# Second-stage transposes of the per-layer vector rows into the score banks, their load wait and their eviction

A Trainium2 kernel in raw Bass, reviewed for correctness before it was run.

## The reference

~~~python
import math
import jax, jax.numpy as jnp
from jax import lax
import numpy as np
D_MODEL = 1024
BATCH = 1
SEQ = 256
DEPTH = 2
MLA_HEADS = 8
MLA_NOPE = 64
MLA_ROPE = 32
MLA_V = 64
MLA_Q_RANK = 384
MLA_KV_RANK = 256
DIFF_HEADS = 4
DIFF_HD = 64
DIFF_VD = 2 * DIFF_HD
CONV_CH = 512
CONV_K = 31
D_FF = 2816
FFN_CONV_K = 3
ROPE_THETA = 10000.0
Q_BLOCK = 128
NORM_EPS = 1e-6
N_BRANCH = 3
N_MOD = 6
DIFF_Q_COLS = DIFF_HEADS * 2 * DIFF_HD
DIFF_V_COLS = DIFF_HEADS * DIFF_VD
CONV_COLS = 2 * CONV_CH
GATE_COLS = N_BRANCH * D_MODEL
IN_SIZES = (MLA_Q_RANK, MLA_KV_RANK, MLA_ROPE, DIFF_Q_COLS, DIFF_Q_COLS, DIFF_V_COLS, CONV_COLS, GATE_COLS)
IN_COLS = sum(IN_SIZES)
kernel_name = 'hybrid_mla_diffattn_conformer_convffn_adaln'
def rms_norm(x, g):
    xf = x.astype(jnp.float32)
    y = xf * lax.rsqrt(jnp.mean(xf * xf, axis=-1, keepdims=True) + NORM_EPS)
    return (y * g.astype(jnp.float32)).astype(x.dtype)
def layer_norm(x, g, b):
    xf = x.astype(jnp.float32)
    mu = jnp.mean(xf, axis=-1, keepdims=True)
    xc = xf - mu
    var = jnp.mean(xc * xc, axis=-1, keepdims=True)
    return (xc * lax.rsqrt(var + NORM_EPS) * g.astype(jnp.float32) + b.astype(jnp.float32)).astype(x.dtype)
def rope_tables(positions, dim):
    inv = 1.0 / (ROPE_THETA ** (jnp.arange(0, dim, 2, dtype=jnp.float32) / dim))
    ang = positions.astype(jnp.float32)[..., None] * inv
    return jnp.cos(ang), jnp.sin(ang)
def apply_rope(x, cos, sin):
    shape = (cos.shape[0],) + (1,) * (x.ndim - 3) + cos.shape[1:]
    cs = cos.reshape(shape)
    sn = sin.reshape(shape)
    xf = x.astype(jnp.float32)
    x1, x2 = jnp.split(xf, 2, axis=-1)
    return jnp.concatenate([x1 * cs - x2 * sn, x2 * cs + x1 * sn], axis=-1).astype(x.dtype)
def causal_dwconv(x, w, b):
    k = w.shape[0]
    y = lax.conv_general_dilated(x, w[:, None, :].astype(x.dtype), window_strides=(1,), padding=[(k - 1, 0)],
                                 dimension_numbers=('NWC', 'WIO', 'NWC'), feature_group_count=x.shape[-1])
    return y + b.astype(x.dtype)
def causal_block_attention(q, k, v, scale, combine):
    bsz, g, m, s, dk = q.shape
    nb = s // Q_BLOCK
    qb = q.reshape(bsz, g, m, nb, Q_BLOCK, dk).transpose(3, 0, 1, 2, 4, 5)
    kpos = jnp.arange(s)
    def body(args):
        qi, i = args
        sc = jnp.einsum('bgmtd,bgmsd->bgmts', qi, k).astype(jnp.float32) * scale
        qpos = i * Q_BLOCK + jnp.arange(Q_BLOCK)
        mask = kpos[None, :] <= qpos[:, None]
        sc = jnp.where(mask, sc, jnp.finfo(jnp.float32).min)
        p = jax.nn.softmax(sc, axis=-1)
        w = combine(p).astype(v.dtype)
        return jnp.einsum('bgts,bgsd->bgtd', w, v)
    out = lax.map(body, (qb, jnp.arange(nb)))
    return out.transpose(1, 2, 0, 3, 4).reshape(bsz, g, s, v.shape[-1])
def token_mixer(h, cos_r, sin_r, cos_d, sin_d, lambda_init, w_in, q_norm_g, w_uq, kv_norm_g, w_ukv, w_out_mla,
                diff_lambda, diff_subln_g, w_out_diff, conv_dw_w, conv_dw_b, conv_ln_g, conv_ln_b, w_out_conv, w_o):
    bsz, s, _ = h.shape
    proj = h @ w_in
    q_lat, kv_lat, k_rope, dq, dk, dv, conv_in, gate_in = jnp.split(
        proj, np.cumsum(IN_SIZES)[:-1].tolist(), axis=-1)
    q = rms_norm(q_lat, q_norm_g) @ w_uq
    q = q.reshape(bsz, s, MLA_HEADS, MLA_NOPE + MLA_ROPE).transpose(0, 2, 1, 3)
    q_nope, q_pe = q[..., :MLA_NOPE], q[..., MLA_NOPE:]
    q_pe = apply_rope(q_pe, cos_r, sin_r)
    kv = rms_norm(kv_lat, kv_norm_g) @ w_ukv
    kv = kv.reshape(bsz, s, MLA_HEADS, MLA_NOPE + MLA_V).transpose(0, 2, 1, 3)
    k_nope, v_a = kv[..., :MLA_NOPE], kv[..., MLA_NOPE:]
    k_pe = apply_rope(k_rope[:, None], cos_r, sin_r)
    qa = jnp.concatenate([q_nope, q_pe], axis=-1)[:, :, None]
    ka = jnp.concatenate([k_nope, jnp.broadcast_to(k_pe, (bsz, MLA_HEADS, s, MLA_ROPE))], axis=-1)[:, :, None]
    o_a = causal_block_attention(qa, ka, v_a, 1.0 / math.sqrt(MLA_NOPE + MLA_ROPE), lambda p: p[:, :, 0])
    y_a = o_a.transpose(0, 2, 1, 3).reshape(bsz, s, MLA_HEADS * MLA_V) @ w_out_mla
    qd = apply_rope(dq.reshape(bsz, s, DIFF_HEADS, 2, DIFF_HD).transpose(0, 2, 3, 1, 4), cos_d, sin_d)
    kd = apply_rope(dk.reshape(bsz, s, DIFF_HEADS, 2, DIFF_HD).transpose(0, 2, 3, 1, 4), cos_d, sin_d)
    vd = dv.reshape(bsz, s, DIFF_HEADS, DIFF_VD).transpose(0, 2, 1, 3)
    dl = diff_lambda.astype(jnp.float32)
    lam = jnp.exp(jnp.sum(dl[0] * dl[1])) - jnp.exp(jnp.sum(dl[2] * dl[3])) + lambda_init
    o_b = causal_block_attention(qd, kd, vd, 1.0 / math.sqrt(DIFF_HD),
                                 lambda p: p[:, :, 0] - lam * p[:, :, 1])
    o_b = rms_norm(o_b, diff_subln_g) * (1.0 - lambda_init)
    y_b = o_b.transpose(0, 2, 1, 3).reshape(bsz, s, DIFF_HEADS * DIFF_VD) @ w_out_diff
    a, g = jnp.split(conv_in, 2, axis=-1)
    u = a * jax.nn.sigmoid(g)
    u = causal_dwconv(u, conv_dw_w, conv_dw_b)
    u = jax.nn.silu(layer_norm(u, conv_ln_g, conv_ln_b))
    y_c = u @ w_out_conv
    gates = jax.nn.sigmoid(gate_in).reshape(bsz, s, N_BRANCH, D_MODEL)
    merged = gates[:, :, 0] * y_a + gates[:, :, 1] * y_b + gates[:, :, 2] * y_c
    return merged @ w_o
def conv_gated_mlp(h, w_up, ffn_conv_w, ffn_conv_b, w_down):
    u = causal_dwconv(h @ w_up, ffn_conv_w, ffn_conv_b)
    a, b = jnp.split(u, 2, axis=-1)
    return (jax.nn.silu(a) * b) @ w_down
def setup_inputs(seed: int = 0) -> dict:
    key = jax.random.key(seed)
    ks = jax.random.split(key, 32)
    f32 = jnp.float32
    L, D = DEPTH, D_MODEL
    def dense(k, shape, fan_in, gain=1.0):
        return jax.random.normal(k, shape, f32) * (gain * fan_in ** -0.5)
    def gain_vec(k, shape):
        return 1.0 + 0.05 * jax.random.normal(k, shape, f32)
    def bias(k, shape):
        return 0.01 * jax.random.normal(k, shape, f32)
    x = jax.random.normal(ks[0], (BATCH, SEQ, D), f32)
    c = jax.random.normal(ks[1], (BATCH, D), f32)
    positions = (jnp.arange(SEQ, dtype=jnp.int32)[None, :]
                 + jax.random.randint(ks[2], (BATCH, 1), 0, 1024, dtype=jnp.int32))
    return {
        'x': x,
        'c': c,
        'positions': positions,
        'ada_w': dense(ks[3], (L, D, N_MOD * D), D, 0.5),
        'ada_b': bias(ks[4], (L, N_MOD * D)),
        'norm1_g': gain_vec(ks[5], (L, D)),
        'w_in': dense(ks[6], (L, D, IN_COLS), D),
        'q_norm_g': gain_vec(ks[7], (L, MLA_Q_RANK)),
        'w_uq': dense(ks[8], (L, MLA_Q_RANK, MLA_HEADS * (MLA_NOPE + MLA_ROPE)), MLA_Q_RANK),
        'kv_norm_g': gain_vec(ks[9], (L, MLA_KV_RANK)),
        'w_ukv': dense(ks[10], (L, MLA_KV_RANK, MLA_HEADS * (MLA_NOPE + MLA_V)), MLA_KV_RANK),
        'w_out_mla': dense(ks[11], (L, MLA_HEADS * MLA_V, D), MLA_HEADS * MLA_V),
        'diff_lambda': 0.1 * jax.random.normal(ks[12], (L, 4, DIFF_HD), f32),
        'diff_subln_g': gain_vec(ks[13], (L, DIFF_VD)),
        'w_out_diff': dense(ks[14], (L, DIFF_HEADS * DIFF_VD, D), DIFF_HEADS * DIFF_VD),
        'conv_dw_w': dense(ks[15], (L, CONV_K, CONV_CH), CONV_K),
        'conv_dw_b': bias(ks[16], (L, CONV_CH)),
        'conv_ln_g': gain_vec(ks[17], (L, CONV_CH)),
        'conv_ln_b': bias(ks[18], (L, CONV_CH)),
        'w_out_conv': dense(ks[19], (L, CONV_CH, D), CONV_CH),
        'w_o': dense(ks[20], (L, D, D), D),
        'norm2_g': gain_vec(ks[21], (L, D)),
        'w_up': dense(ks[22], (L, D, 2 * D_FF), D),
        'ffn_conv_w': dense(ks[23], (L, FFN_CONV_K, 2 * D_FF), FFN_CONV_K),
        'ffn_conv_b': bias(ks[24], (L, 2 * D_FF)),
        'w_down': dense(ks[25], (L, D_FF, D), D_FF),
        'final_g': gain_vec(ks[26], (D,)),
    }
def reference(x, c, positions, ada_w, ada_b, norm1_g, w_in, q_norm_g, w_uq, kv_norm_g, w_ukv, w_out_mla,
              diff_lambda, diff_subln_g, w_out_diff, conv_dw_w, conv_dw_b, conv_ln_g, conv_ln_b, w_out_conv, w_o,
              norm2_g, w_up, ffn_conv_w, ffn_conv_b, w_down, final_g):
    cos_r, sin_r = rope_tables(positions, MLA_ROPE)
    cos_d, sin_d = rope_tables(positions, DIFF_HD)
    cos_r, sin_r, cos_d, sin_d = (t.astype(x.dtype) for t in (cos_r, sin_r, cos_d, sin_d))
    c_act = jax.nn.silu(c)
    for l in range(DEPTH):
        lambda_init = 0.8 - 0.6 * math.exp(-0.3 * l)
        mod = (c_act @ ada_w[l] + ada_b[l])[:, None, :]
        sh1, sc1, gt1, sh2, sc2, gt2 = jnp.split(mod, N_MOD, axis=-1)
        h = rms_norm(x, norm1_g[l]) * (1.0 + sc1) + sh1
        x = x + gt1 * token_mixer(h, cos_r, sin_r, cos_d, sin_d, lambda_init, w_in[l], q_norm_g[l], w_uq[l],
                                  kv_norm_g[l], w_ukv[l], w_out_mla[l], diff_lambda[l], diff_subln_g[l],
                                  w_out_diff[l], conv_dw_w[l], conv_dw_b[l], conv_ln_g[l], conv_ln_b[l],
                                  w_out_conv[l], w_o[l])
        h = rms_norm(x, norm2_g[l]) * (1.0 + sc2) + sh2
        x = x + gt2 * conv_gated_mlp(h, w_up[l], ffn_conv_w[l], ffn_conv_b[l], w_down[l])
    return rms_norm(x, final_g)
_drawn_inputs = setup_inputs
def setup_inputs(seed=0):
    import zlib
    import numpy as np
    out = dict(_drawn_inputs(seed))
    spreads = {}
    factors = {'ada_b': 3.662,
     'norm1_g': 3.902,
     'q_norm_g': 8.0,
     'kv_norm_g': 8.0,
     'diff_lambda': 6.994,
     'diff_subln_g': 6.115,
     'conv_dw_b': 8.0,
     'conv_ln_g': 6.705,
     'conv_ln_b': 8.0,
     'ffn_conv_b': 8.0}
    for name, (base, spread) in spreads.items():
        noise = np.random.default_rng([zlib.crc32(name.encode()), seed]).standard_normal(out[name].shape)
        drawn = base * np.exp(spread * noise) if base else spread * noise
        out[name] = __import__('jax').numpy.asarray(drawn.astype(out[name].dtype))
    for name, factor in factors.items():
        out[name] = (out[name] * factor).astype(out[name].dtype)
    return out
~~~

## The kernel before

This version failed with a data race:

~~~text
PsumBankConflict: PSUM bank conflict (core 0): PE WRITE(SC0) and the earlier PE WRITE(SC0) both use PSUM bank 2, partitions 0-31, and nothing orders them: the earlier instruction is PE instruction #224 and engine PE is only synchronized with PE instructions through #171. PSUM collision: two Tensor Engine matmuls from different row tiles (stationary operands at SBUF partitions 64 and 0, tiling mode 64x128) write the same PSUM bank quadrant (partitions 0-127 and 0-127) without ordering. The PE array runs different row tiles of one tiling mode concurrently; on trn2 this is NRT error 1004 (PSUM_COLLISION) at 4 or more fp32 columns per matmul and silently wrong sums at 1-2 columns. Order the two with a semaphore wait, or put them on different banks. (neuron-cc's scheduler fences such pairs, in a pass concourse does not run; Tile serializes the accesses to each PSUM bank.)
Prior Instruction I-4337 :  PE Matmult out=[dt.float32@SC0_set:[[512, 128], [1, 62]]] in=[dt.float32@cst_set+16832:[[262, 62], [1, 62]], dt.float32@rows_set+73728:[[1152, 62], [1, 128]]] start_tensor_calc=True stop_tensor_calc=True is_transpose=True tile_size=(64, 128) tile_position=(64, 0) 
Current Instruction I-4340 :  PE Matmult out=[dt.float32@SC0_set+384:[[512, 128], [1, 44]]] in=[dt.float32@cst_set:[[262, 44], [1, 44]], dt.float32@rows_set+384:[[1152, 44], [1, 128]]] start_tensor_calc=True stop_tensor_calc=True is_transpose=True tile_size=(64, 128) tile_position=(0, 0)  update:S[vec_rest_turned]++1
~~~

Parts that the change does not touch are left out, as marked.

~~~python
import math
from contextlib import ExitStack
import concourse.bass as bass
import numpy as np
from concourse import mybir
F32 = mybir.dt.float32
F32R = mybir.dt.float32r
BF16 = mybir.dt.bfloat16
I32 = mybir.dt.int32
ALU = mybir.AluOpType
ACT = mybir.ActivationFunctionType
AX = mybir.AxisListType
P = 128
LAYERS, D, T = 2, 1024, 256
DT = D // P
HEADS_M, NOPE, ROPE, QR, KVR = 8, 64, 32, 384, 256
QT, KVT = QR // P, KVR // P
HEADS_D, HD = 4, 64
CONV_CH, TAPS = 512, 31
CT = CONV_CH // P
FF, FTAPS = 2816, 3
FT = FF // P
EPS = 1e-6
SCALE_M = 1.0 / math.sqrt(NOPE + ROPE)
SCALE_D = 1.0 / math.sqrt(HD)
MASKED = -1e30
COL_K_ROPE = QR + KVR
COL_DQ = COL_K_ROPE + 2 * ROPE
COL_DK = COL_DQ + 2 * HEADS_D * HD
COL_DV = COL_DK + 2 * HEADS_D * HD
COL_CONV_A = COL_DV + 2 * HEADS_D * HD
COL_CONV_G = COL_CONV_A + CONV_CH
COL_GATE = COL_CONV_G + CONV_CH
LAT = 0
DIFF = LAT + 3
MLA = DIFF + 5 * 2
OUTS = MLA + 5 * 4
WO = OUTS + 6
UP = WO + 4
DOWN = UP + 2 * FF // 256
CHUNKS = DOWN + FT // 2
RAW = 4
SLOT = 2048
UP_LOOPS = 4
assert CHUNKS % RAW == 0 and LAYERS == 2
GROUPS = 4
PB_DIFF, PB_MLA, PB_OUTS, PB_WO, PB_UP = 4, 12, 32, 44, 48
PB_USES = PB_UP + 22
TR_USES = ["Rq0", "Rk0", "TD0", "Rq1", "TD1", "Rk1", "TD2", "TD3", "TM0A", "TM0B", "TM1A", "TM1B", "TM2A", "TM2B",
           "TM3A", "TM3B"]
OB_USES = ["V0", "PD0", "V1", "PD1", "PD2", "PD3", "PM0", "PM1", "PM2", "PM3"]
ST_USES = ["N1", "LAT", "SUB0", "SUB1", "LNS", "LNQ", "N2"]
SC_USES = ["D0", "D1", "D2", "D3", "M0", "M1", "M2", "M3"]
ROPED = ["Rq0", "Rk0", "Rq1", "Rk1", "RM0", "RM1", "RM2", "RM3"]
SCORES_AT = {6: "D0", 8: "D1", 11: "D2", 13: "D3", 16: "M0", 21: "M1", 26: "M2", 31: "M3"}
TRANSPOSE_AT = {8: "TD0", 10: "TD1", 13: "TD2", 15: "TD3", 18: "TM0A", 19: "TM0B", 23: "TM1A", 24: "TM1B",
                28: "TM2A", 29: "TM2B", 33: "TM3A", 34: "TM3B"}
VALUES_AT = {9: "PD0", 11: "PD1", 14: "PD2", 16: "PD3", 21: "PM0", 26: "PM1", 31: "PM2", 35: "PM3"}
ROTATE_AT = {4: ["Rq0"], 5: ["Rk0"], 7: ["Rkr"], 9: ["Rq1"], 10: ["Rk1"], 15: ["RM0"], 20: ["RM1"], 25: ["RM2"],
             30: ["RM3"]}
STATS_AT = {3: "LAT", 17: "SUB0", 22: "SUB1", 27: "LNS", 29: "LNQ"}
TAPS_AT = {8 + i: (0, 1 + 30 * i // 9, 1 + 30 * (i + 1) // 9) for i in range(9)}
TAPS_AT.update({17 + i: (1, 1 + 3 * i, 4 + 3 * i) for i in range(10)})
ADA_PART = 4
ADA_PARTS = [2, 3, 4, 5]
ADA_ONCE, ADA_GAP, ADA_CHUNKS = 8, 12, 16
ADA_STEPS = [1, 4, 7, 10, 14, 18, 23, 27, 31, 33, 35, 37] + [None] * 4
ADA_LOADS = [n + 1 for n in ADA_STEPS[:ADA_GAP]] + [39, 40, 42, 41]
ADA_BUF = [0] * ADA_GAP + [1, 2, 3, 0] * 2
ADA_REDUCE_AT = {12: 0, 29: 1, 39: 2, UP + 4 * UP_LOOPS: 3}
assert len(ADA_STEPS) == ADA_CHUNKS and UP + 4 * UP_LOOPS == 59
SUM_PARTS = [0, 1, 3]
SUM_STEPS = [66, 67, 67, 68, 69, 70, 70, 71, 72, 73, 73, 73]
SUM_LOADS = [59, 60, 61, 62, 70, 71, 71, 72, 73, 74, 74, 75]
SUM_BUF = [1, 2, 3, 0] * 3
SUM_REDUCE_AT = {69: 0, 72: 1, 74: 2}
# ... lines 77 to 87 left out
def ada_done(l, q):
    return {0: l * 16 + 4, 1: 8, 2: l * 12 + 12, 3: l * 12 + 16}[q]
V_N1, V_N2, V_ADAB, V_QG, V_KVG, V_CB, V_LNG, V_LNB, V_SUB, V_FB = 0, 8, 16, 64, 67, 69, 73, 77, 81, 82
ROWS_A = V_FB + 2 * FT
V_CW = ROWS_A
ROWS_B = TAPS * CT
V_FW = V_CW + ROWS_B
V_LAM = V_FW + FTAPS * 2 * FT
NV = V_LAM + 2
C_ID, C_RD, C_INV, C_LAM = 0, 128, 256, 258
C_MASK = C_LAM + 2 * LAYERS
NC_CONST = C_MASK + 384
TWO_PI_1, TWO_PI_2 = 6.28125, 0.0019350051879882812
TWO_PI_3 = 2 * math.pi - TWO_PI_1 - TWO_PI_2
ROUND = 1.5 * 2.0**23
def constants():
# ... lines 104 to 113 left out
    c[:, C_INV] = np.tile(inv(HD), 4)
    turn = np.concatenate([-inv(ROPE), inv(ROPE)])
    c[NOPE:NOPE + 2 * ROPE, C_INV + 1] = np.tile(turn, 2)
# ... lines 117 to 121 left out
V_LINKS_UP = 14
FREE = 1
VEC_LOADS, VEC_FIRST = 13, 3
# ... lines 125 to 156 left out
def trunk_kernel(nc, x, c, positions, ada_w, ada_b, norm1_g, w_in, q_norm_g, w_uq, kv_norm_g, w_ukv, w_out_mla,
# ... lines 158 to 160 left out
    with stack:
        def sb(name, shape, dt=F32, where=stack):
            return where.enter_context(nc.sbuf_tensor(name, shape, dt))
        def bank(name):
            return stack.enter_context(nc.psum_tensor(name, [P, 512], F32))
        def sem(name):
            return stack.enter_context(nc.semaphore(name))
# ... lines 168 to 201 left out
        rdev = sb("rdev", [P, 512])
        ident = cst[:, C_ID:C_ID + P]
        nmax = sb("nmax", [P, 4])
        esum = sb("esum", [P, 4])
        rsum = sb("rsum", [P, 4])
        first = ExitStack()
        rows = sb("rows", [P, 9, P], F32, first)
        lam_in = sb("lam_in", [P, LAYERS, 4, HD], F32, first)
        lam_p = sb("lam_p", [P, LAYERS, 2, HD], F32, first)
# ... lines 211 to 218 left out
        G = sb("G", [P, 24, T], F32, mix)
# ... lines 220 to 234 left out
        W = sb("W", [P, 2, 384], F32, heads)
# ... lines 236 to 247 left out
        E = flat_xn[:, 0:768].rearrange("p (m s) -> p m s", m=2)
        vD = [flat_xn[:, 768 + i * 512:768 + (i + 1) * 512].rearrange("p (k t) -> p k t", k=2) for i in range(2)]
        PT = [PT0, flat_xn[:, 1024:1024 + 384]]
# ... lines 251 to 257 left out
        mlp = ExitStack()
        gH = sb("gH", [P, FT, T], F32R, mlp)
        gL = sb("gL", [P, FT, T], F32R, mlp)
        ups = sb("ups", [P, 4, 2, T], F32, mlp)
        ca, cb, th, gy = (ups[:, i, :, :] for i in range(4))
        sums = [ups[:, i:i + 2, :, :].rearrange("p a k t -> p (a k t)") for i in (0, 2)]
        mlp.close()
        below = ExitStack()
        sb("below_fin", [P, 2 * FT, T], F32, below)
        fin = sb("fin", [P, DT, T], F32, below)
        below.close()
        PB = [bank("PB0"), bank("PB1")]
        SC = [bank("SC0"), bank("SC1")]
        TR = bank("TR")
        OB = bank("OB")
        ST = bank("ST")
        MI = bank("MI")
        DN = [SC[0], SC[1], TR, OB]
        OUT = [PB, SC]
# ... lines 277 to 290 left out
        pre_used, pre_out, pre_full, pre_read = (
            sem(n) for n in ("group_products", "group_rows_out", "group_collected", "group_added"))
        s_vec_rest, s_vtr_rest, s_vt_rest = sem("vec_rest_in"), sem("vec_rest_turned"), sem("vecs_rest_made")
        scale_ready, rms_ready = sem("scale_ready"), sem("rms_inverted")
        v_link, p_link = sem("v_link"), sem("p_link")
# ... lines 296 to 312 left out
        vectors = [(V_ADAB, 0, by_rows(ada_b)), (V_N1, 0, by_rows(norm1_g)), (V_N2, 0, by_rows(norm2_g)),
                   (V_QG, 0, by_rows(q_norm_g)), (V_KVG, 0, by_rows(kv_norm_g)), (V_CB, 0, by_rows(conv_dw_b)),
                   (V_LNG, 0, by_rows(conv_ln_g)), (V_LNB, 0, by_rows(conv_ln_b)), (V_SUB, 0, by_rows(diff_subln_g)),
                   (V_FB, 0, by_rows(ffn_conv_b)),
                   (0, 1, conv_dw_w.rearrange("l k (c p) -> (k c) l p", p=P)),
                   (0, 2, ffn_conv_w[:, 0:2, :].rearrange("l k (c p) -> (k c) l p", p=P)),
                   (0, 3, ffn_conv_w[:, 2, :].rearrange("l (c p) -> c l p", p=P))]
        assert len(vectors) == VEC_LOADS
        def load_vectors(eng, some, done):
            for at, q, v in some:
                eng.dma_start(rows[at:at + v.shape[0], q:8:4, :], v).then_inc(done, 16)
        block = stack.enter_context(nc.Block())
        @block.sync
        def _(sp):
# ... lines 327 to 337 left out
            def load(l, n, r=0):
                s = n % RAW
                if n < RAW:
                    sp.wait_ge(down_used, RAW + l * (FT // 2) + n - RAW + 1)
                elif n - RAW >= DOWN:
                    sp.wait_ge(down_used, RAW + l * (FT // 2) + n - RAW - DOWN + 1)
                else:
                    where, count = last_use(n - RAW)
                    if where == "pb":
                        sp.wait_ge(pb_full, l * PB_USES + count + 4 * r)
                    else:
                        sp.wait_ge(ob_full, l * len(OB_USES) + count)
                if n < LAT + 2:
                    src = in_v[l, :, :, n * 256:(n + 1) * 256]
# ... lines 352 to 400 left out
            load(0, 2)
            load_vectors(sp, vectors[VEC_FIRST:], s_vec_rest)
            sp.dma_start(lam_in[:, :, :, :].rearrange("p l a b -> p (l a b)"),
                         diff_lambda.rearrange("(o l) a b -> o (l a b)", o=1).broadcast_to([P, LAYERS * 4 * HD])).then_inc(s_lam, 16)
            sp.dma_start(mask[:, :], consts[:, C_MASK:NC_CONST]).then_inc(s_mask, 16)
            def load_sum(b):
# ... lines 407 to 409 left out
                else:
                    sp.wait_ge(ada_sum, 2 * (b - 3))
                at = SUM_BUF[b]
                sp.dma_start(ada[at][:, :, :],
                             ada_v[:, (LAYERS - 1) * DT + 2 * i:(LAYERS - 1) * DT + 2 * i + 2,
                                   1024 * part:1024 * (part + 1)]).then_inc(ada_in[at], 16)
            def ada_behind(l, n):
                a = ADA_LOADS.index(n) if n in ADA_LOADS else None
# ... lines 418 to 431 left out
            for l in range(LAYERS):
                for n in range(UP):
                    if l or n > 2:
                        load(l, n)
                    ada_behind(l, n)
                with sp.Fori(0, UP_LOOPS) as r:
                    for j in range(4):
                        load(l, UP + j, r)
                for n in range(UP + 4 * UP_LOOPS, CHUNKS):
                    load(l, n)
                    ada_behind(l, n)
            for a in range(2):
                sp.wait_ge(out_ready[a], 2)
                sp.dma_start(out[0, a * P:(a + 1) * P, :],
                             xn[:, 4 * a:4 * a + 4, :].rearrange("p k t -> p (k t)")).then_inc(s_out, 16)
            sp.wait_ge(s_out, 32)
        @block.gpsimd
        def _(pool):
            chain = Chain(pool, p_link)
            link = chain.link
            pool.wait_ge(s_cst, 16)
            pool.tensor_copy(identb[:, :], ident)
            pool.wait_ge(s_pos, 16)
            link(pool.tensor_copy(turns[:, 0, :], pos_i[:, :]))
            pool.tensor_scalar(ang[:, 1, :], turns[:, 0, :], cst[:, C_INV + 1:C_INV + 2], None, ALU.mult)
            link(pool.tensor_scalar(ang[:, 0, :], turns[:, 0, :], cst[:, C_INV:C_INV + 1], None, ALU.mult))
            link(pool.tensor_scalar(turns[:, :, :], ang[:, :, :], 1.0 / (2 * math.pi), ROUND, ALU.mult, ALU.add))
            link(pool.tensor_scalar(turns[:, :, :], turns[:, :, :], ROUND, None, ALU.subtract))
            flat2 = lambda t: t[:, :, :].rearrange("p k t -> p (k t)")
            for part in (TWO_PI_1, TWO_PI_2, TWO_PI_3):
                link(pool.tensor_scalar(flat2(sin), flat2(turns), -part, None, ALU.mult))
                link(pool.tensor_tensor(flat2(ang), flat2(ang), flat2(sin), ALU.add))
            edge = float(np.nextafter(np.float32(math.pi), np.float32(0)))
            pool.tensor_scalar(ang[:, :, :], ang[:, :, :], edge, -edge, ALU.min, ALU.max).then_inc(s_ang, 1)
            pool.wait_ge(s_mask, 16)
            pool.tensor_copy(maskb[:, :], mask[:, :]).then_inc(s_const, 1)
            pool.wait_ge(sq_ready, LAYERS * 2 * DT + 1)
            for k in range(1, DT - 2):
                pool.wait_ge(sq_ready, LAYERS * 2 * DT + k + 1)
                ins = pool.tensor_tensor(buf[:, 0, :], buf[:, 0, :], buf[:, k, :], ALU.add)
                if k < DT - 3:
                    link(ins)
            ins.then_inc(fin_sum, 1)
        @block.scalar
        def _(act):
            act.dma_start(rows[0:DT, 8, :], c[0, :].rearrange("(k p) -> k p", p=P)).then_inc(s_cvec, 16)
            act.dma_start(cst[:, :], consts[:, 0:C_MASK]).then_inc(s_cst, 16)
            act.dma_start(rows[DT:2 * DT, 8, :], final_g.rearrange("(k p) -> k p", p=P)).then_inc(s_cvec, 16)
            load_vectors(act, vectors[0:VEC_FIRST], s_vec)
            act.wait_ge(s_vt, 1)
            act.activation(c_act[:, 1, :], c_act[:, 0, :], ACT.Tanh, scale=0.5).then_inc(s_cth, 1)
            def evict_first(l):
                act.activation(vec_all[:, l, 0:V_QG], SC[0][:, l * V_QG:(l + 1) * V_QG], ACT.Copy).then_inc(s_vt, 1)
            def evict_rest(l):
                act.wait_ge(s_vtr_rest, l + 1)
                for at, count, b in ((V_QG, ROWS_A - V_QG, 0), (V_CW, ROWS_B, P), (V_FW, 4 * FT, 2 * P),
                                     (V_FW + 4 * FT, 2 * FT, 3 * P)):
                    ins = act.activation(vec_all[:, l, at:at + count], SC[l][:, b:b + count], ACT.Copy)
                ins.then_inc(s_vt_rest, 1)
            def ada_evict(count):
                act.wait_ge(ada_used, count)
                act.activation(ada_rows[:, :], MI[:, :], ACT.Copy).then_inc(ada_out, 1)
            def ada_evict_at(l, n):
                q = ADA_REDUCE_AT.get(n)
                if q is None:
                    return
                if q == 1:
                    if l < LAYERS - 1:
                        ada_evict(ada_done(l, q))
                else:
                    ada_evict(ada_done(l, q))
            def squares(l, which):
                for k in range(DT):
                    if which == 0:
                        act.wait_ge(x_ready, l * DT + k + 1)
                    elif k % 2 == 0:
                        u = PB_WO + k // 2
                        act.wait_ge(pb_read[u % 2], FREE + l * (PB_USES // 2) + u // 2 + 1)
                    act.activation(buf[:, k, :], xT[:, k, :], ACT.Square).then_inc(sq_ready, 1)
            def tables():
                act.wait_ge(s_ang, 1)
                act.wait_ge(s_ones, 1)
                act.activation(turns[:, :, :], ang[:, :, :], ACT.Abs).then_inc(s_abs, 1)
                act.activation(sin[:, 0, :], ang[:, 0, :], ACT.Sin)
                act.activation(turnM[96:128, :], ang[96:128, 1, :], ACT.Sin)
                act.wait_ge(s_abs, 1)
                act.activation(cos[:, 0, :], turns[:, 0, :], ACT.Sin, bias=half_pi[:, :], scale=-1.0)
                act.activation(turnM[0:96, :], turns[0:96, 1, :], ACT.Sin, bias=half_pi[0:96, :],
                               scale=-1.0).then_inc(s_table, 1)
            def high(l, n, r=0):
                s, size = n % RAW, chunk_size(n)
                act.wait_ge(raw_in[s], (l * (CHUNKS // RAW) + n // RAW + 1 + r) * 16)
                act.activation(wH[s][:, 0:size], raw[s][:, 0:size], ACT.Copy).then_inc(w_hi, 1)
            def full(l, u, r=0):
                act.wait_ge(pb_full, l * PB_USES + u + 1 + 4 * r)
                return PB[u % 2]
            def st_done(l, use):
                act.wait_ge(st_full, l * len(ST_USES) + ST_USES.index(use) + 1)
            def root(l, which):
                act.wait_ge(st_full, l * len(ST_USES) + ST_USES.index(("N1", "N2")[which]) + 1)
                act.activation(rdev[:, 0:T], ST[:, 0:T], ACT.Sqrt, bias=eps[:, :], scale=1.0 / D).then_inc(st_read, 1)
                if l + which:
                    tanh_again(l, which)
            def tanh_again(l, which):
                act.wait_ge(touched, FREE + 2 * l + which)
                act.activation(touch[:, :], eps[:, :], ACT.Tanh).then_inc(touched, 1)
            def shifted(l, which, some=range(DT)):
                for k in some:
                    act.wait_ge(xn_ready, l * 2 * DT + which * DT + k + 1)
                    shift = mod[:, 3 * which * DT + k:3 * which * DT + k + 1]
                    act.activation(hH[:, k, :], xn[:, k, :], ACT.Identity, bias=shift).then_inc(h_hi, 1)
            def exps(l, use):
                act.wait_ge(nb_ready, l * len(SC_USES) + SC_USES.index(use) + 1)
                for m in range(2):
                    for b, (lo, hi) in enumerate(((0, 128), (128, 384))):
                        i = 2 * m + b
                        ins = act.activation(E[:, m, lo:hi], SC[m][:, lo:hi], ACT.Exp, bias=nmax[:, i:i + 1],
                                             accum_out=esum[:, i:i + 1])
                ins.then_inc(e_ready, 1)
# ... lines 551 to 648 left out
            def up_step(l, n, r=0):
# ... lines 650 to 657 left out
                dst = (ca, cb)[b]
                act.wait_ge(gy_ready, FREE + l * (FT // 2) + i + 2 * r)
                for t in range(2):
                    col = b * FT + 2 * i + t
                    ins = act.activation(dst[:, t, :], pb[:, t * T:(t + 1) * T], ACT.Identity,
                                         bias=vec[:, bass.ds(V_FB + col + 4 * r, 1)],
                                         scale=vec[:, bass.ds(V_FW + 2 * 2 * FT + col + 4 * r, 1)])
                ins.then_inc(tap_ready, 1)
                if b == 0:
                    high(l, n + 2, r)
                if b == 1:
                    act.wait_ge(gy_ready, FREE + l * (FT // 2) + i + 1 + 2 * r)
                    act.activation(gH[:, bass.ds(2 * i + 4 * r, 2), :].rearrange("p k t -> p (k t)"),
                                   gy[:, :, :].rearrange("p k t -> p (k t)"), ACT.Copy).then_inc(g_hi, 1)
# ... lines 672 to 732 left out
        def _(dve):
# ... lines 734 to 838 left out
            def row_max(l, use):
                dve.wait_ge(sc_full, l * len(SC_USES) + SC_USES.index(use) + 1)
                for m in range(2):
                    for b, (lo, hi) in enumerate(((0, 128), (128, 384))):
                        i = 2 * m + b
                        ins = dve.tensor_reduce(nmax[:, i:i + 1], SC[m][:, lo:hi], AX.X, ALU.max, negate=True)
                ins.then_inc(nb_ready, 1)
            def weights(l, use):
# ... lines 847 to 864 left out
            def taps(pair, k0, k1):
                for k in range(TAPS - 1 - k0, TAPS - 1 - k1, -1):
                    for t in (2 * pair, 2 * pair + 1):
                        ins = dve.scalar_tensor_tensor(cv[:, t, :], up_pad[:, t, k:k + T],
                                                       vec[:, V_CW + k * CT + t:V_CW + k * CT + t + 1], cv[:, t, :],
                                                       ALU.mult, ALU.add)
                        if (pair, k, t) == (1, 0, CT - 1):
# ... lines 872 to 874 left out
            def mixer_step(l, n):
# ... lines 876 to 885 left out
                if n in (DIFF + 4, DIFF + 9):
# ... lines 887 to 894 left out
                    for t in (2 * i, 2 * i + 1):
                        ins = dve.tensor_scalar(cv[:, t, :], up_pad[:, t, TAPS - 1:],
                                                vec[:, V_CW + (TAPS - 1) * CT + t:V_CW + (TAPS - 1) * CT + t + 1],
                                                vec[:, V_CB + t:V_CB + t + 1], ALU.mult, ALU.add)
                    link(ins)
# ... lines 900 to 909 left out
                if n == 4:
                    dve.wait_ge(st_read, FREE + l * len(ST_USES) + 2)
                    link(dve.reciprocal(rdev[:, :], rdev[:, :]))
                    for k in range(QT + KVT):
                        g, part = (V_QG + k, 0) if k < QT else (V_KVG + k - QT, T)
                        ins = dve.scalar_tensor_tensor(lat[:, k, :], lat[:, k, :], vec[:, g:g + 1], rdev[:, part:part + T],
                                                       ALU.mult, ALU.mult)
# ... lines 917 to 962 left out
                if n >= OUTS:
                    b, half = divmod(n - OUTS, 2)
                    for u in range(2):
                        i = 2 * half + u
                        use = PB_OUTS + 2 * (n - OUTS) + u
                        dve.wait_ge(pb_full, l * PB_USES + use + 1)
                        at = (1, 2, 0)[b] * DT + 2 * i
                        g = flat(G[:, at:at + 2, :])
                        dst = flat(buf[:, 2 * i:2 * i + 2, :])
                        to = dst if b == 0 else flat(xn[:, 2 * i:2 * i + 2, :])
# ... lines 973 to 987 left out
            def ada_work(l, n):
                for at, q in ADA_REDUCE_AT.items():
                    if at + 1 == n and q == 1:
                        if l < LAYERS - 1:
                            ada_end(ADA_PARTS[q], ada_order(l, q), vec)
                    elif at + 1 == n:
                        ada_end(ADA_PARTS[q], ada_order(l, q), vec)
                        if q == 2:
# ... lines 996 to 998 left out
            def ada_sums(l, n):
                steps = [b for b in range(len(SUM_STEPS)) if SUM_STEPS[b] == n]
                ends = [j for at, j in SUM_REDUCE_AT.items() if at + 1 == n]
                if not steps + ends:
                    return
# ... lines 1004 to 1023 left out
            def up_step(l, n, r=0):
                i, b = divmod(n - UP, 2)
                u = PB_UP + n - UP
                pb, dst = PB[u % 2], (ca, cb)[b]
                tap = lambda k, t: vec[:, bass.ds(V_FW + k * 2 * FT + b * FT + 2 * i + t + 4 * r, 1)]
                if b == 1:
                    dve.wait_ge(th_ready, l * (FT // 2) + i + 1 + 2 * r)
                    link(dve.scalar_tensor_tensor(flat(gy[:, :, :]), flat(th[:, :, :]), 1.0, flat(ca[:, :, :]), ALU.add, ALU.mult))
                    low(l, n + 2, r)
# ... lines 1033 to 1047 left out
                if b == 1:
                    dve.wait_ge(g_hi, l * (FT // 2) + i + 1 + 2 * r)
                    dve.tensor_tensor(flat(gL[:, bass.ds(2 * i + 4 * r, 2), :]), flat(gy[:, :, :]),
                                      flat(gH[:, bass.ds(2 * i + 4 * r, 2), :]).bitcast(F32), ALU.subtract).then_inc(g_lo, 1)
            def add_down(l, k):
                if k == 0:
                    dve.wait_ge(mi_read, l * 6 + 4)
                if k == DT - 2:
                    dve.wait_ge(down_used, RAW + (l + 1) * (FT // 2))
                elif k % 2 == 0:
                    dve.wait_ge(down_done, l * 3 + k // 2 + 1)
# ... lines 1059 to 1061 left out
            def flush_vectors(l):
                if l == 0:
                    dve.wait_ge(s_vt_rest, LAYERS)
                link(dve.tensor_copy(vec[:, :], vec_all[:, l, :]))
                dve.tensor_scalar_mul(vec[:, V_CW:V_CW + ROWS_B], vec[:, V_CW:V_CW + ROWS_B], 0.5)
                dve.tensor_scalar_mul(half_b[:, :], vec[:, V_LNB:V_LNB + CT], 0.5)
                link(dve.tensor_scalar(sub_g[:, :], vec[:, V_SUB:V_SUB + 1], vec[:, V_LAM + 1:V_LAM + 2], None, ALU.mult))
# ... lines 1069 to 1106 left out
                chain.n = 0
                with dve.Fori(0, UP_LOOPS) as r:
                    chain.base = ahead + r * V_LINKS_UP
                    for j in range(4):
                        up_step(l, UP + j, r)
                assert chain.n == V_LINKS_UP, chain.n
                chain.n, chain.base = ahead + UP_LOOPS * V_LINKS_UP, 0
                for n in range(UP + 4 * UP_LOOPS, DOWN):
                    ada_work(l, n)
                    up_step(l, n)
                for n in range(DOWN, CHUNKS):
                    ada_sums(l, n)
                    if n + 2 < CHUNKS:
                        low(l, n + 2)
                if l < LAYERS - 1:
                    low(l + 1, 0)
                if l < LAYERS - 1:
                    for k in range(DT):
                        add_down(l, k)
                if l < LAYERS - 1:
                    low(l + 1, 1)
            for k in range(DT):
                add_down(LAYERS - 1, k)
                if k % 2:
                    for j in (k - 1, k):
                        dve.wait_ge(x_ready, LAYERS * DT + j + 1)
                        dve.tensor_scalar(fin[:, j, :], xT[:, j, :], fin_g[:, j:j + 1], None, ALU.mult).then_inc(fin_y, 1)
            dve.wait_ge(fin_root, 1)
            dve.reciprocal(rdev[:, 0:4], rdev[:, 0:4]).then_inc(fin_rms, 1)
            dve.wait_ge(fin_rms, 1)
            for a in range(2):
                dve.wait_ge(out_turned, a + 1)
                dve.tensor_scalar(flat(xn[:, 4 * a:4 * a + 2, :]), OUT[a][0][:, :], rdev[:, 2 * a:2 * a + 1], None,
                                  ALU.mult).then_inc(out_ready[a], 1)
        @block.tensor
        def _(pe):
            def after(s, count):
                pe.wait_ge(s, count)
            after(s_cst, 16)
            after(s_cvec, 32)
            pe.transpose(MI[:, 0:2 * DT], rows[0:2 * DT, 8, :], ident[0:2 * DT, 0:2 * DT]).then_inc(s_vtr, 1)
            after(s_x, 16)
            x_rows = xn[:, :, :].rearrange("p (a k) t -> p a (k t)", a=2)
            for b in range(4):
                for k in (2 * b, 2 * b + 1):
                    for a in range(2):
                        ins = pe.transpose(DN[b][:, (k % 2) * T + a * P:(k % 2) * T + (a + 1) * P],
                                           x_rows[:, a, k * P:(k + 1) * P], ident)
                ins.then_inc(s_xtr, 1)
            after(s_vec, 16 * VEC_FIRST)
            after(x_ready, 2)
            for l in range(LAYERS):
                pe.transpose(SC[0][:, l * V_QG:(l + 1) * V_QG], rows[0:V_QG, 4 * l, :],
                             ident[0:V_QG, 0:V_QG]).then_inc(s_vtr, 1)
            def turn_rest(l):
                for q, (lo, hi) in enumerate(((V_QG, ROWS_A), (0, ROWS_B), (0, 4 * FT), (0, 2 * FT))):
                    ins = pe.transpose(SC[l][:, q * P:q * P + hi - lo], rows[lo:hi, 4 * l + q, :], ident[lo:hi, lo:hi])
                ins.then_inc(s_vtr_rest, 1)
            after(s_ones, 1)
            after(s_vt, 1)
            def ada_products(src, i):
                for k in range(2):
                    for half in range(2):
                        q = 2 * k + half
                        ins = pe.matmul(MI[32 * q:32 * q + 32, :], c_col[:, 2 * i + k, :],
                                        src[:, k, half * 512:(half + 1) * 512], start=(i == 0), stop=(i == ADA_PART - 1),
                                        tile_position=(0, 32 * q), skip_group_check=True)
                ins.then_inc(ada_used, 1)
            def reduce_sums(j):
                after(mi_read, 4 + j)
                after(ada_sum, 2 * ADA_PART * (j + 1))
                for m in range(DT):
                    ins = pe.matmul(MI[:, 2 * m:2 * m + 2], sums[j % 2][:, m * P:(m + 1) * P], ones[:, 0:2], start=True,
                                    stop=True, skip_group_check=True)
                ins.then_inc(mi_full, 1)
            def reduce_ada(evicts):
                after(ada_out, evicts)
                for m in range(4):
                    ins = pe.matmul(MI[:, m:DT:4], ada_rows[:, m * P:(m + 1) * P], halves[:, :], start=True, stop=True,
                                    skip_group_check=True)
                ins.then_inc(mi_full, 1)
            def norm_sum(l, which):
                after(st_read, FREE + l * len(ST_USES) + ST_USES.index(("N1", "N2")[which]))
                for k in range(DT):
                    after(sq_ready, l * 2 * DT + which * DT + k + 1)
                    ins = pe.matmul(ST[:, 0:T], ones[:, :], buf[:, k, :], start=(k == 0), stop=(k == DT - 1))
                ins.then_inc(st_full, 1)
            after(s_silu, 1)
            def split_ready(l, n, r=0):
                after(w_lo[n % RAW], l * (CHUNKS // RAW) + n // RAW + 1 + r)
                return wH[n % RAW], wL[n % RAW]
            def pb_free(l, u, r=0):
                after(pb_read[u % 2], FREE + l * (PB_USES // 2) + u // 2 + 2 * r)
                return PB[u % 2]
            def free(l, s, uses, use):
                after(s, FREE + l * len(uses) + uses.index(use))
            def blocks(out, wh, wl, at, m, kt, xh, xl, first=True, last=True):
                for k in range(kt):
                    a, b = at(wh, k), at(wl, k)
                    pe.matmul(out, a, xh(k), start=first and k == 0, stop=False, skip_group_check=True)
                    pe.matmul(out, a, xl(k), start=False, stop=False, skip_group_check=True)
                    ins = pe.matmul(out, b, xh(k), start=False, stop=last and k == kt - 1, skip_group_check=True)
                return ins
            def cols(width, c0, m):
                return lambda w, k: w[:, k * width + c0:k * width + c0 + m]
            def pair(pb, wh, wl, width, c0, kt, xh, xl, ready=None):
                if ready is not None:
                    return abreast(pb, wh, wl, width, c0, kt, xh, xl, ready)
                for t in range(2):
                    ins = blocks(pb[:, t * T:(t + 1) * T], wh, wl, cols(width, c0 + t * P, P), P, kt, xh, xl)
                return ins
            def abreast(pb, wh, wl, width, c0, kt, xh, xl, ready):
                for k in range(kt):
                    after(*ready(k))
                    for t in range(2):
                        out, at = pb[:, t * T:(t + 1) * T], cols(width, c0 + t * P, P)
                        a, b = at(wh, k), at(wl, k)
                        pe.matmul(out, a, xh(k), start=k == 0 and t == 0, stop=False, skip_group_check=True)
                        pe.matmul(out, a, xl(k), start=False, stop=False, skip_group_check=True)
# ... lines 1226 to 1228 left out
            def statistic(l, use):
# ... lines 1230 to 1244 left out
                if sums is None:
                    pe.matmul(ST[:, :], ones[:, :], oBq[:, 2 * i:2 * i + 2, :].rearrange("p k t -> p (k t)"), start=True,
                              stop=True).then_inc(st_full, 1)
                    return
                for src, kt, at in sums:
                    for k in range(kt):
                        ins = pe.matmul(ST[:, at:at + T], ones[:, :], src[:, k, :], start=(k == 0), stop=(k == kt - 1))
                ins.then_inc(st_full, 1)
            def group_products(g, h):
# ... lines 1254 to 1259 left out
            def collect(g):
                after(pre_out, g + 1)
                for m in range(4):
                    at = 8 * g + 2 * m
                    ins = pe.matmul(OB[:, at:at + 2], ada_rows[:, m * P:(m + 1) * P], ones[:, 0:2], start=True, stop=True,
                                    skip_group_check=True)
                ins.then_inc(pre_full, 1)
            def first_chunk(n, g):
                wh, wl = split_ready(0, n)
                for k in (2 * g, 2 * g + 1):
                    after(h_lo, k + 1)
                    for t in range(2):
                        out, at = PB[n][:, t * T:(t + 1) * T], cols(256, t * P, P)
                        pe.matmul(out, at(wh, k), hh(k), start=k == 0 and t == 0, stop=False, skip_group_check=True)
                        pe.matmul(out, at(wh, k), hl(k), start=False, stop=False, skip_group_check=True)
                        ins = pe.matmul(out, at(wl, k), hh(k), start=False, stop=k == DT - 1, skip_group_check=True)
                if g == GROUPS - 1:
                    ins.then_inc(pb_full, 1)
# ... lines 1278 to 1281 left out
            def attention(l, n):
                if n in VALUES_AT:
# ... lines 1284 to 1293 left out
                    else:
                        u = PB_MLA + 5 * int(use[2]) + 2
                        after(pb_read[u % 2], FREE + l * (PB_USES // 2) + u // 2 + 1)
                        for t, (t0, at) in enumerate(((0, slice(0, T)), (P, slice(T, T + P)))):
                            for m in range(2):
                                r = slice(64 * m, 64 * m + 64)
                                ins = pe.matmul(OB[r, t0:T], vM[int(use[2]) % 2][:, t, r], PT[m][:, at], start=(t == 0),
                                                stop=(t == 1), tile_position=(0, 64 * m), skip_group_check=True)
                        ins.then_inc(ob_full, 1)
                if n in TRANSPOSE_AT:
# ... lines 1304 to 1307 left out
                    for b in range(3):
                        ins = pe.transpose(TR[:, b * P:(b + 1) * P], W[:, m, b * P:(b + 1) * P], ident)
                    ins.then_inc(tr_full, 1)
                for use in ROTATE_AT.get(n, ()):
# ... lines 1312 to 1319 left out
                if n in SCORES_AT:
# ... lines 1321 to 1333 left out
                    for m in range(2):
                        pe.matmul(SC[m][:, 0:128], q[m][:, 0:P], k[m][:, 0:P], start=True, stop=False, skip_group_check=True)
                    for m in range(2):
                        pe.matmul(SC[m][:, 128:384], q[m][:, P:T], k[m][:, :], start=False, stop=False, skip_group_check=True)
                    for m in range(2):
                        ins = pe.matmul(diagonal(SC[m][:, 0:384]), identb[:, :], diagonal(maskb[:, :]), start=False,
                                        stop=True, skip_group_check=True)
                    ins.then_inc(sc_full, 1)
# ... lines 1342 to 1364 left out
            def chunk(l, n, r=0):
# ... lines 1366 to 1435 left out
                else:
                    i = n - DOWN
                    after(g_lo, l * (FT // 2) + i + 1)
                    for k in range(DT):
                        ins = blocks(DN[k // 2][:, (k % 2) * T:(k % 2 + 1) * T], wh, wl, cols(1024, k * P, P), P, 2,
# ... lines 1441 to 1492 left out
            def turned(k):
                after(fin_y, k + 1)
                for a in range(2):
                    ins = pe.transpose(OUT[a][k // 4][:, (k % 4) * P:(k % 4 + 1) * P], fin[:, k, a * P:(a + 1) * P], ident)
                    if k % 4 == 3:
                        ins.then_inc(out_turned, 1)
# ... lines 1499 to 1513 left out
_INS = ["x", "c", "positions", "ada_w", "ada_b", "norm1_g", "w_in", "q_norm_g", "w_uq", "kv_norm_g", "w_ukv", "w_out_mla",
        "diff_lambda", "diff_subln_g", "w_out_diff", "conv_dw_w", "conv_dw_b", "conv_ln_g", "conv_ln_b", "w_out_conv",
        "w_o", "norm2_g", "w_up", "ffn_conv_w", "ffn_conv_b", "w_down", "final_g"]
def kernel(**inputs):
# ... lines 1518 to 1521 left out
    for name in _INS + ["consts"]:
# ... lines 1523 to 1536 left out
        args.append(nc.dram_tensor(f"in_{name}", a.shape, mybir.dt.from_np(a.dtype), kind="ExternalInput").ap())
    out = nc.dram_tensor("out_0", (1, T, D), F32, kind="ExternalOutput").ap()
# ... lines 1539 to 1542 left out
~~~

## The change

The kernel loads its small per-layer vectors in two stages, so that the first norm can start early. The second stage is transposed on the PE into one PSUM bank per layer and copied into `vec_all`. The change transposes the first block from partition 0 over all `ROWS_A` rows, so every transpose of the stage sits at row position 0. The eviction then picks up its part at column `V_QG`, and the helper itself waits for the ten remaining loads.

~~~diff
--- before.py
+++ after.py
@@ -483,9 +483,9 @@
             def evict_first(l):
                 act.activation(vec_all[:, l, 0:V_QG], SC[0][:, l * V_QG:(l + 1) * V_QG], ACT.Copy).then_inc(s_vt, 1)
             def evict_rest(l):
                 act.wait_ge(s_vtr_rest, l + 1)
-                for at, count, b in ((V_QG, ROWS_A - V_QG, 0), (V_CW, ROWS_B, P), (V_FW, 4 * FT, 2 * P),
+                for at, count, b in ((V_QG, ROWS_A - V_QG, V_QG), (V_CW, ROWS_B, P), (V_FW, 4 * FT, 2 * P),
                                      (V_FW + 4 * FT, 2 * FT, 3 * P)):
                     ins = act.activation(vec_all[:, l, at:at + count], SC[l][:, b:b + count], ACT.Copy)
                 ins.then_inc(s_vt_rest, 1)
             def ada_evict(count):
@@ -1158,10 +1158,11 @@
             for l in range(LAYERS):
                 pe.transpose(SC[0][:, l * V_QG:(l + 1) * V_QG], rows[0:V_QG, 4 * l, :],
                              ident[0:V_QG, 0:V_QG]).then_inc(s_vtr, 1)
             def turn_rest(l):
-                for q, (lo, hi) in enumerate(((V_QG, ROWS_A), (0, ROWS_B), (0, 4 * FT), (0, 2 * FT))):
-                    ins = pe.transpose(SC[l][:, q * P:q * P + hi - lo], rows[lo:hi, 4 * l + q, :], ident[lo:hi, lo:hi])
+                after(s_vec_rest, 16 * (VEC_LOADS - VEC_FIRST))
+                for q, count in enumerate((ROWS_A, ROWS_B, 4 * FT, 2 * FT)):
+                    ins = pe.transpose(SC[l][:, q * P:q * P + count], rows[0:count, 4 * l + q, :], ident[0:count, 0:count])
                 ins.then_inc(s_vtr_rest, 1)
             after(s_ones, 1)
             after(s_vt, 1)
             def ada_products(src, i):
~~~

## The check

The check is the build for the chip, then a run in the instruction-level simulator with its race detector on. The run must end, and the outputs must be finite and agree with the reference within bounds. The ways it can end:

A. it passes
B. a data race: two accesses to the same memory (SBUF, PSUM or DRAM) that nothing orders, a PSUM bank conflict among them
C. a semaphore race: a wait that different increments can meet, or an increment or clear that is not ordered with a wait and can change what the wait sees
D. deadlock or hang: instructions wait on each other for ever, whether the build finds the cycle, the simulator stops, or the run times out
E. NaN or inf turns up in an output or on the way
F. wrong values: finite, but they differ from the reference by more than the check allows
G. a read of memory that was never written or still holds another tile's data, or an access out of bounds
H. the build refuses the kernel: no space, an operand or instruction that the hardware rules do not allow, or a check of the builder such as low-precision accumulation
I. the chip stops the program with an error

## The review, before the run

**Row tiles in SC0 and SC1 (the old failure).**
- The old first transpose had 62 rows starting at partition 64, so it ran in tile (64,128) at position (64,0). The last has 44 rows and ran in the same mode at (0,0). They shared a bank with no order between them.
- The row counts are now `ROWS_A` = 82 + 44 = 126, `ROWS_B` = 31·4 = 124, `4 * FT` = 88 and `2 * FT` = 44. The first three need the full 128-row array. Only the last runs in the 64-row mode, at (0,0).
- The earlier `rows[0:V_QG, 4 * l, :]` transposes also start at row 0, so they share a row tile with the 44-row one.
- The reported rule concerns different row tiles of one tiling mode. In the old run the 124-row transpose directly followed the 62-row one, unordered, and was not reported. Mixing modes is therefore no finding.

**Later use of the same banks.**
- The D0 scores may use 64-row operands at partition 64 in SC[1], after the 44-row transpose at (0,0).
- The order runs from `s_vtr_rest` to `evict_rest`, then `s_vt_rest`, then `dve.wait_ge(s_vt_rest, LAYERS)` in `flush_vectors`. DVE results follow that the PE must wait for before n = 6. The gain `vec[:, g:g + 1]` at n = 4 already needs the flush.
- The call sites are not shown, so this chain is inferred.

**WAR against `evict_first`.**
- The block now covers columns 0–125 of SC[0] instead of 0–61. It newly overlaps the bytes that `evict_first(1)` reads, 64–127.
- Bank conflicts are judged by bank and quadrant, so the old write already needed order against both reads, and it was not reported.

**Layout.**
- Column j of the first block is row j, so `SC[l][:, 64:126]` goes to `vec_all[:, l, 64:126]`. That is what the new `b = V_QG` says.
- The others start at 128, 256 and 384, with lengths 124, 88 and 44. The last ends at 428, inside 512, and none overlap. The destinations are 126–249, 250–337 and 338–381, leaving `V_LAM` = 382 untouched.

**Uninitialised reads.**
- Rows 0–63 come from the three ACT loads: N1 0–7, N2 8–15, ADAB 16–63. `after(s_vec, 16 * VEC_FIRST)` precedes them on the PE.
- Rows 64–125 are filled without a gap: 3 + 2 + 4 + 4 + 4 + 1 + 44 = 62. Planes 1, 2 and 3 hold exactly 124, 88 and 44 rows.

**Semaphore counts.**
- `vectors[VEC_FIRST:]` holds 10 loads of 16 each, 160 in all. The wait is 16·(13 − 3) = 160, the full total, so no partial mix of completions can satisfy it. The second call waits for the same value again.
- `s_vtr_rest` still rises once per layer, against `l + 1`.

**Deadlock from the new wait.**
- SP issues the ten loads straight after `load(0, 2)`, and `load_vectors` contains no wait.
- The old message puts the first transpose at PE instruction 224. This fits a place after chunk 2, which itself needs `load(0, 2)`. The PE then waits for nothing that depends on its own later work.
- The hidden position of `flush_vectors(0)` relative to `low` could still matter, but the change does not move it.

**Reuse of `rows`.** Its space is released to later buffers such as G. The old reads of partitions 64–125 in the same plane needed the same protection, so the wider partition range adds no new requirement.

**Numerics.** These are fp32 transposes through the PE's transpose mode, as for x. Each has `start` and `stop` set. By the Trainium skill's PSUM page, `first_mm` clears status bits and not data, so the four blocks coexist in a bank.

**Least trusted place.** The hidden call sites of `turn_rest`, `evict_rest` and `flush_vectors` deserve the least trust. The old run stopped inside the first call, so `turn_rest(1)` and everything after it has not been exercised in that run.

Chances: A 77%, B 9%, C 1%, D 5%, E 1%, F 4%, G 1%, H 1%, I 1%.

Forecast: A.

## The result

The version passed the check.

## Why

**Row tiles in SC[0].** The earlier run decides this place. Its prior instruction reads `rows_set+73728` and `cst_set+16832`. With row pitches of 1152 and 262 these are 64·1152 and 64·262 + 64, so partition 64 of plane 0 and the identity at (64, 64). That is trip q = 0 of `turn_rest(0)`, 62 rows, with `tile_position=(64, 0)`. The current instruction reads `rows_set+384`, plane 3 from partition 0: trip q = 3, 44 rows, with `tile_position=(0, 0)`. Both have `tile_size=(64, 128)`, and no semaphore lies between them.

After the change, `rows[0:count, 4 * l + q, :]` always starts at partition 0, and the counts are 126, 124, 88 and 44. Only the last fits a 64-row tile. No transpose of this stage sits at row position 64 any more, so the reported pair is gone. It was removed by placement; no wait was added between the four writes. In the old run the 124-row and 88-row transposes lay between the reported two, and neither was named.

**Columns in the eviction.** Row j of plane 0 becomes column j of the bank, so the second-stage part now lies at columns 64 to 125. The eviction follows with `(V_QG, ROWS_A - V_QG, V_QG)`. Had the 0 stayed there, `vec_all[:, l, 64:126]` would have received 62 values from the norm and `ada_b` rows: finite, wrong gains and biases. That slip was not run. The other blocks start at 128, 256 and 384, and the first ends at 125, so none overlap.

**Written rows.** The wider block also reads rows 0 to 63. The three ACT loads fill them (8 + 8 + 48), and `after(s_vec, 16 * VEC_FIRST)` comes earlier on the PE. Rows 64 to 125 come from the seven SP loads into plane 0: 3 + 2 + 4 + 4 + 4 + 1 + 44 = 62.

**The load wait.** `after(s_vec_rest, 16 * (VEC_LOADS - VEC_FIRST))` waits for 160, the full sum of ten loads. A smaller count could be met by a mix of partial completions. The old run reached the fourth transpose without a report on `rows`, which suggests that some order existed already. Whether the new wait is redundant is not settled.

**Reads by `evict_first`.** The wider block overwrites columns 64 to 127 except the last two, which `evict_first(1)` reads. The shown `after(s_vt, 1)` does not cover that read by itself: `act.wait_ge(s_vt, 1)` on ACT expects an increment before any of those evictions. The pass shows that an order exists; the line that makes it is not shown.

**Not settled.** The chain from `s_vtr_rest` through `s_vt_rest` and `dve.wait_ge(s_vt_rest, LAYERS)` to the D0 scores was inferred, since the call sites are left out. The pass shows that the later use of both banks is ordered, without showing which wait does it.

## On a chip

The pass leaves open how the chip treats the 88-row transpose followed by the 44-row one, which write the same bank in different tiling modes with no wait between them. The Trainium skill's page "PSUM — Partial Sum Buffer" says that different row tiles of the array must not access one bank at the same time, and reports a measurement for different row tiles of one mode only. Nothing shown runs this kernel on a chip.

## The review in hindsight

The forecast was right. The deciding step was taking the row counts (126, 124, 88, 44) and seeing that only the last still falls into the 64-row mode, at (0,0). The review then used the old run against the remaining doubt: "In the old run the 124-row transpose directly followed the 62-row one, unordered, and was not reported." Matching `b = V_QG` with the new column of each row showed that the eviction reads the right columns.

Two steps in the deadlock paragraph were weaker than they read. "This fits a place after chunk 2" was never counted out from instruction 224. The paragraph also says that `load_vectors` contains no wait, but `load(0, 2)`, directly ahead of it on SP, does wait: `RAW + l * (FT // 2) + n - RAW + 1` is 3 on `down_used`, and who raises it that far is not shown. If chunk 2 does come first on the PE, its own need of `load(0, 2)` covers that wait; the pass shows that the new PE wait closes no cycle through it.

## What to carry to other kernels

In a matmul or transpose whose operand is a slice of partitions, the start partition sets the row position of the tile, and the row count bears on the tiling mode. The Trainium skill's page "TensorE: Matmul & The Clock Gate" says the tile position must match where the operands start. When several small transposes pack into one PSUM bank without waits, list the start partition and row count of each and look for any two that do not use the same row tile: the tool message above concerns pairs of one mode, and how the chip treats pairs of different modes is left open here. When a block is widened to move its start, recheck its reader's column offset, that the added rows are written and waited for, and that the added output columns have no pending reader.
